# A change to a kernel

A Trainium2 kernel in Tile. Each change is traced through the code before it is run; then its result is given, and at the end why.

## The inputs

From the reference program:

~~~python
D_MODEL = 1024
BATCH = 1
SEQ = 512
DEPTH = 1
DEC_BATCH = 8
DEC_SEQ = 4
PAST_LEN = 256
PAGE_SIZE = 128
A_GROUPS = ((128, 1), (512, 4), (2048, 16))
A_HEADS_PER_GROUP = 4
A_HEADS = 12
A_HEAD_DIM = 128
A_WIDTH = A_HEADS * A_HEAD_DIM
A_OUT = A_HEADS_PER_GROUP * A_HEAD_DIM
A_BLOCK = 128
G_HEADS = 8
G_DK = 128
G_DV = 128
G_QK = G_HEADS * G_DK
G_V = G_HEADS * G_DV
G_CONV_CH = 2 * G_QK + G_V
G_CONV = 4
G_CHUNK = 64
N_BRANCH = 2
D_FF = 2816
NORM_EPS = 1e-6
IN_SIZES = (A_WIDTH, A_WIDTH, A_WIDTH, G_CONV_CH, G_V, G_HEADS, G_HEADS, N_BRANCH * D_MODEL)
IN_WIDTH = 3 * A_WIDTH + G_CONV_CH + G_V + 2 * G_HEADS + N_BRANCH * D_MODEL
kernel_name = 'hybrid_dilated_attn_gated_deltanet_step'
_drawn_inputs = setup_inputs
def setup_inputs(seed: int = 0) -> dict:
    key = jax.random.key(seed)
    ks = jax.random.split(key, 24)
    f32 = jnp.float32
    nrm = lambda k, shape, scale: jax.random.normal(k, shape, f32) * scale
    gain = lambda k, shape: 1.0 + 0.02 * jax.random.normal(k, shape, f32)
    wins = [min(w, PAST_LEN) for (w, _) in A_GROUPS]
    kv_shape = lambda wb: (DEPTH, DEC_BATCH, wb, 2, A_HEADS_PER_GROUP, A_HEAD_DIM)
    dt = jnp.exp(jax.random.uniform(ks[14], (DEPTH, G_HEADS), f32, math.log(1e-3), math.log(0.1)))
    return {
        'x_prompt': nrm(ks[0], (BATCH, SEQ, D_MODEL), 1.0),
        'x_sample': nrm(ks[1], (DEC_BATCH, DEC_SEQ, D_MODEL), 1.0),
        'cache_kv_w128': nrm(ks[2], kv_shape(wins[0]), 1.0),
        'cache_kv_w512': nrm(ks[3], kv_shape(wins[1]), 1.0),
        'cache_kv_w2048': nrm(ks[4], kv_shape(wins[2]), 1.0),
        'state_conv': nrm(ks[5], (DEPTH, DEC_BATCH, G_CONV - 1, G_CONV_CH), 1.0),
        'state_ssm': nrm(ks[6], (DEPTH, DEC_BATCH, G_HEADS, G_DK, G_DV), 0.1),
        'norm_ffn1': gain(ks[7], (DEPTH, D_MODEL)),
        'w_ffn1_gu': nrm(ks[8], (DEPTH, D_MODEL, 2 * D_FF), D_MODEL ** -0.5),
        'w_ffn1_down': nrm(ks[9], (DEPTH, D_FF, D_MODEL), D_FF ** -0.5),
        'norm_mix': gain(ks[10], (DEPTH, D_MODEL)),
        'w_in': nrm(ks[11], (DEPTH, D_MODEL, IN_WIDTH), D_MODEL ** -0.5),
        'conv_w': nrm(ks[12], (DEPTH, G_CONV, G_CONV_CH), G_CONV ** -0.5),
        'gdn_a_log': jnp.log(jax.random.uniform(ks[13], (DEPTH, G_HEADS), f32, 1.0, 16.0)),
        'gdn_dt_bias': dt + jnp.log(-jnp.expm1(-dt)),
        'gdn_norm': gain(ks[15], (DEPTH, G_DV)),
        'w_proj_a': nrm(ks[16], (DEPTH, A_OUT, D_MODEL), A_OUT ** -0.5),
        'w_proj_b': nrm(ks[17], (DEPTH, G_V, D_MODEL), G_V ** -0.5),
        'w_out': nrm(ks[18], (DEPTH, D_MODEL, D_MODEL), D_MODEL ** -0.5),
        'norm_ffn2': gain(ks[19], (DEPTH, D_MODEL)),
        'w_ffn2_gu': nrm(ks[20], (DEPTH, D_MODEL, 2 * D_FF), D_MODEL ** -0.5),
        'w_ffn2_down': nrm(ks[21], (DEPTH, D_FF, D_MODEL), D_FF ** -0.5),
        'norm_out': gain(ks[22], (D_MODEL,)),
    }
def setup_inputs(seed=0):
    import zlib
    import numpy as np
    out = dict(_drawn_inputs(seed))
    spreads = {}
    factors = {'norm_ffn1': 4.404,
     'gdn_norm': 47.125,
     'norm_ffn2': 7.503,
     'norm_out': 7.927,
     'cache_kv_w128': 6.884,
     'cache_kv_w512': 3.975,
     'cache_kv_w2048': 3.232}
    for name, (base, spread) in spreads.items():
        noise = np.random.default_rng([zlib.crc32(name.encode()), seed]).standard_normal(out[name].shape)
        drawn = base * np.exp(spread * noise) if base else spread * noise
        out[name] = __import__('jax').numpy.asarray(drawn.astype(out[name].dtype))
    for name, factor in factors.items():
        out[name] = (out[name] * factor).astype(out[name].dtype)
    return out
~~~

## The kernel

This version passes the check below. Parts that the changes do not touch are left out, as marked.

~~~python
import math
from contextlib import ExitStack
import ml_dtypes
import numpy as np
import concourse.bass as bass
import concourse.tile as tile
from concourse import mybir
F32 = mybir.dt.float32
F32R = mybir.dt.float32r
I32 = mybir.dt.int32
AF = mybir.ActivationFunctionType
ALU = mybir.AluOpType
AX = mybir.AxisListType
P = 128
DM = 1024
KT = 8
NPR = 512
NSA = 32
NT = 544
NH = 272
FT = 22
FB = 11
EPS = 1e-6
NEG = -1.0e30
SCALE = 128.0 ** -0.5
SLOPES = [2.0 ** (-8.0 * (i + 1) / 12.0) for i in range(12)]
DIL = (1, 4, 16)
GRP = 4
CHUNK = 8
RING = 4096
C_KA, C_VA, C_QKV, C_Z, C_B, C_A, C_GATE = 1536, 3072, 4608, 7680, 8704, 8712, 8720
CFG = dict(S=62, S2=4, G=4, G2=8, RAW=2, U3=3, H=10, HM=4, LA=4, LAG=4.0, SLACK=0.0, BANKS=3, PRE=3, LOV=("pa", "pb"), CV=0, WARM=4, EP=8, DUE=2, RES=0, RQ="gpsimd")
MIX_ORDER = [("p", 0), ("p", 1), ("a", 0), ("p", 2), ("a", 1), ("p", 3), ("a", 2), ("a", 3), ("p", 4), ("a", 4), ("p", 5), ("a", 5)]
MIX_ORDER += [("p", 6), ("a", 6), ("p", 7), ("a", 7), ("a", 8), ("a", 9), ("a", 10), ("a", 11)]
MIX_ORDER += [("z", n) for n in range(6)] + [("t", n) for n in range(4)] + [("z", n) for n in (6, 7)]
class Meter:
    def __init__(self, nc):
        self.t = dict.fromkeys(("vector", "scalar", "gpsimd", "tensor", "sync", "dma"), 0.0)
        self.ready, self.used = {}, {}
        self.step_end = 0.0
        for n in ("vector", "scalar", "gpsimd", "tensor", "sync"):
            setattr(self, n, Metered(self, getattr(nc, n), n))
    def note(self, eng, op, args, kw):
# ... lines 44 to 51 left out
        psum = any(a.space == bass.MemoryType.PSUM for a in ins)
        name = lambda a: a.tensor.name
        z = (0.0, eng)
        hold = [self.used.get(name(a), z) for a in outs]
# ... lines 56 to 84 left out
    def lag(src, dst):
        if src == dst:
            return {"vector": 0.13, "gpsimd": 0.06}.get(src, 0.0)
        if src == "tensor":
            return 0.2
        return 0.25 if dst == "tensor" else 0.14
    def when(self, a):
        return self.ready[a.tensor.name][0] + 0.25
class Metered:
    def __init__(self, meter, eng, name):
        self.meter, self.eng, self.name = meter, eng, name
    def __getattr__(self, op):
        f = getattr(self.eng, op)
        def call(*args, **kw):
            r = f(*args, **kw)
            self.meter.note(self.name, op, args, kw)
            return r
        return call
class Plan:
    def __init__(self):
        self.tiles = []
        self.ids = {}
    def tid(self, mat, k, c0):
        key = (mat, k, c0)
        if key not in self.ids:
            self.ids[key] = len(self.tiles)
            self.tiles.append(key)
        return self.ids[key]
    def col(self, mat, ks, c0):
        return [self.tid(mat, k, c0) for k in ks]
def stagger(n, tail, head=0):
    out = [(i, h) for h in range(2) for i in range(head)]
    for i in range(head, n - tail):
        out += [(i, 0), (i, 1)]
    out += [(i, h) for h in range(2) for i in range(n - tail, n)]
    return out
# ... lines 121 to 123 left out
    def ffn(which):
        gu, dn = f"w_ffn{which}_gu", f"w_ffn{which}_down"
        for b in range(2):
            order = stagger(FB, 0, 2 if b == 0 else 0) if (which, b) != (1, 0) else stagger(FB, 2, 2)
            for f, h in order:
                f += b * FB
                units.append(("g", which, f, h, pl.col(gu, range(KT), f * P)))
                units.append(("u", which, f, h, pl.col(gu, range(KT), (FT + f) * P)))
            for n, h in stagger(KT, 0 if b == 0 else 2 if which == 1 else 4):
                units.append(("d", which, b, n, h, pl.col(dn, range(b * FB, b * FB + FB), n * P)))
    def gates(n):
        for ab in range(2):
            for h in range(2):
                units.append(("gate", n, ab, h, pl.col("w_in", range(KT), C_GATE + ab * 1024 + n * P)))
# ... lines 138 to 172 left out
    same = blk4[:, None] == blk4[None, :]
# ... lines 174 to 201 left out
    at = np.concatenate(t0 + [t1, t2, ts], 1)
    eye32 = np.repeat(np.eye(32, dtype=np.float32).reshape(4, 256), 32, 0)
    return np.ascontiguousarray(mats), at.astype(ml_dtypes.bfloat16), np.ascontiguousarray(eye32)
def layer(tc, A):
    nc = tc.nc
    pl, units = make_plan()
    with ExitStack() as ctx:
        ctx.enter_context(tc.manual_schedule())
        cp = ctx.enter_context(tc.tile_pool(name="cp", bufs=1))
        sp = ctx.enter_context(tc.tile_pool(name="sp", bufs=1))
        pp = ctx.enter_context(tc.tile_pool(name="pp", bufs=1, space=bass.MemoryType.PSUM))
        dp = ctx.enter_context(tc.tile_pool(name="dp", bufs=1, space=bass.MemoryType.DRAM))
        b = Builder(tc, nc, A, pl, units, cp, sp, pp, dp)
        b.build()
        b.phase.close()
class Builder:
    def __init__(self, tc, nc, A, pl, units, cp, sp, pp, dp):
        self.tc, self.nc, self.A, self.pl, self.units = tc, Meter(nc), A, pl, units
# ... lines 220 to 232 left out
        self.live = 0
# ... lines 234 to 236 left out
    def room(self, keeps):
        return max([v for v in self.rest.values() if keeps or v < 16], default=0)
    def need(self, n, keeps=False, room=None, spare=0):
        while self.live + n + (self.room(keeps) if room is None else room) + spare > CFG["S"]:
            yield "w"
        self.live += n
    def until(self, ok):
        k = 0
        while not ok():
            assert k < 20000 and self.side, self.stuck()
            self.force()
            k += 1
    def reserve(self, n):
        self.until(lambda: self.live + n + self.room(True) <= CFG["S"])
        self.live += n
    def free(self, n):
        self.live -= n
    def enter_phase(self, name):
        self.phase.close()
        self.phase = ExitStack()
        self.mp = self.phase.enter_context(self.tc.tile_pool(name=name, bufs=1))
    def nm(self, s):
        self.uid += 1
        return f"{s}_{self.uid}"
    def S(self, shape=(P, NT), dt=F32, name="s"):
        return self.sp.tile(list(shape), dt, tag="S", name=self.nm(name), bufs=CFG["S"])
    def S2(self, i, shape=(P, NT), dt=F32, name="s2"):
        return self.T(shape, dt, "S2", CFG["S2"], name) if i < CFG["S2"] else self.S(shape, dt, name)
    def ring(self, tag, bufs, t):
        names = self.rings.setdefault((id(self.phase), tag), [])
        names.append(t.tensor.name)
        if len(names) > bufs and names[-1 - bufs] in self.nc.used:
            self.nc.used[names[-1]] = self.nc.used[names[-1 - bufs]]
        return t
    def T(self, shape, dt=F32, tag="tiny", bufs=8, name=None):
        return self.ring(tag, bufs, self.mp.tile(list(shape), dt, tag=tag, name=self.nm(name or tag), bufs=bufs))
    def H(self, dt=F32):
        return self.T([P, NH], dt, "H", CFG["HM"] if self.in_mix else CFG["H"])
    def M(self, shape, dt=F32, name="m"):
        n = self.nm(name)
        return self.mp.tile(list(shape), dt, tag=n, name=n)
    def M4(self, name, shape, dt=F32):
        return self.T(shape, dt, name, 1)
    def U3(self, shape, dt=F32, name="u3"):
        return self.T(shape, dt, "U3", CFG["U3"], name)
    def C(self, shape, dt=F32, name="c"):
        n = self.nm(name)
        return self.cp.tile(list(shape), dt, tag=n, name=n)
    def mm_ps(self):
        self.nps += 1
        if not self.in_mix and self.nps % 8 > 2:
            return self.sd_ps()
        return self.ring("mm", 3, self.pp.tile([P, 512], F32, tag="mm", name=self.nm("mm"), bufs=3))
    def sd_ps(self):
        t = self.ring("sd", 5, self.pp.tile([P, 512], F32, tag="sd", name=self.nm("sd"), bufs=5))
        self.banks.append(t.tensor.name)
        return t
    def D(self, shape, name="d"):
        n = self.nm(name)
        return self.dp.tile(list(shape), F32, tag=n, name=n)
    def tt(self, out, a, b, op, eng=None):
        return (eng or self.nc.vector).tensor_tensor(out, a, b, op=op)
    def ts(self, out, a, s1, s2, op0, op1=None, eng=None):
        kw = {} if op1 is None else {"op1": op1}
        return (eng or self.nc.vector).tensor_scalar(out, a, s1, s2, op0=op0, **kw)
    def stt(self, out, a, s, b, op0, op1, eng=None):
        return (eng or self.nc.vector).scalar_tensor_tensor(out, a, s, b, op0=op0, op1=op1)
    def dma(self, out, a):
        return self.nc.sync.dma_start(out, a)
    def act(self, out, a, f, **kw):
        return self.nc.scalar.activation(out, a, f, **kw)
    def mm(self, out, lhsT, rhs, start=True, stop=True):
        return self.nc.tensor.matmul(out, lhsT, rhs, start=start, stop=stop)
    def tr(self, out, a):
        n = a.shape[0]
        return self.nc.tensor.transpose(out, a, self.ident[:n, :n])
    def rsqrt(self, out, v, tmp, steps):
        oi, vi = out.bitcast(I32), v.bitcast(I32)
        self.ts(oi, vi, 1, None, ALU.logical_shift_right)
        self.ts(oi, oi, -1, 0x5F1FFFF9, ALU.mult, ALU.add)
        for k in range(steps):
            a, b = (-0.703952253, 0.703952253 * 2.38924456) if k == 0 else (-0.5, 1.5)
            self.tt(tmp, out, out, ALU.mult)
            self.stt(tmp, tmp, a, v, ALU.mult, ALU.mult)
            self.stt(out, tmp, b, out, ALU.add, ALU.mult)
    def load_raw(self, upto):
        nch = self.A["in_W_dram"].shape[0]
        while self.next_raw <= min(upto, nch - 1):
            c = self.next_raw
            pool, tag, bufs = self.sp, "raw", CFG["RAW"]
            if c % 3 == 2 and not self.in_mix and c * CHUNK // GRP not in self.resident:
                pool, tag, bufs = self.mp, "raw2", 1
            r = self.ring(tag, bufs, pool.tile([P, CHUNK * P], F32, tag=tag, name=self.nm("raw"), bufs=bufs))
            getattr(self.nc, CFG["RQ"] if self.in_mix else "sync").dma_start(r, self.A["in_W_dram"][c])
            self.raws[c] = r
            self.next_raw += 1
    def plan_groups(self):
        self.last_use, self.resident = {}, set()
        first_pa = next(i for i, u in enumerate(self.units) if u[0] == "pa")
        first_ba = next(i for i, u in enumerate(self.units) if u[0] == "ba")
        for i, u in enumerate(self.units):
            for t in u[-1]:
                self.last_use[t // GRP] = i
                if first_ba <= i < first_pa:
                    self.resident.add(t // GRP)
        self.held = {"G": [], "G2": []}
    def split_next(self, ui, pool=None):
        k = self.next_group
        c = k * GRP // CHUNK
        for tag, bufs in (("G2", CFG["G2"]), ("G", CFG["G"])):
            if tag == "G2" and (k in self.resident or self.in_mix):
                continue
            self.held[tag] = [g for g in self.held[tag] if self.last_use[g] >= ui]
# ... lines 350 to 356 left out
        src = self.raws[c][:, o:o + GRP * P]
        mem = self.mp if tag == "G2" else self.sp
        t = self.ring(tag, bufs, mem.tile([P, 2, GRP * P], F32R, tag=tag, name=self.nm("G"), bufs=bufs))
        self.act(t[:, 0, :], src, AF.Copy)
# ... lines 361 to 368 left out
    def w(self, i):
        t = self.groups[i // GRP]
        o = (i % GRP) * P
        return t[:, 0, o:o + P], t[:, 1, o:o + P]
    def prefetch(self, ui):
        last = max(self.units[ui][-1]) // GRP
        while self.next_group <= last:
            ok = self.split_next(ui)
            assert ok, ("weights", ui, self.units[ui][0], self.held)
        ng = -(-len(self.pl.tiles) // GRP)
        self.top = max(self.top, last)
        while ui >= 3 and self.next_group <= min(self.top + CFG["LA"], ng - 1):
            if not self.split_next(ui, True if ui < CFG["EP"] else None):
                break
    def split(self, hi, lo, src, eng=None):
        self.act(hi, src, AF.Copy)
        self.tt(lo, src, hi, ALU.subtract, eng)
    def build(self):
        nc, A = self.nc, self.A
# ... lines 388 to 394 left out
        def load_x(h, ns):
            s = self.sl(h)
            for n in ns:
                (nc.gpsimd if (n, h) == (1, 0) else nc.sync).dma_start(self.x[n][:, s], A["in_x_dram"][:, n, s])
# ... lines 399 to 405 left out
        for _ in range(CFG["WARM"]):
# ... lines 407 to 419 left out
        def seq(f, h, after):
            for n in range(KT):
                f(n, h)
                for pool in after.get(n, ()):
                    self.split_next(0, pool)
# ... lines 425 to 435 left out
    def sl(self, h):
        return slice(h * NH, (h + 1) * NH)
    def norm_acc(self, n, h):
# ... lines 439 to 442 left out
        else:
# ... lines 444 to 447 left out
            else:
                self.tt(self.acc[h][0], self.acc[h][0], q, ALU.add, self.nc.gpsimd)
        if self.last:
            self.act(self.x[n][:, s], self.x[n][:, s], AF.Copy, scale=self.wn[3][:, n:n + 1])
    def xw_tile(self, n, h, which):
        s = self.sl(h)
        if n == 0 and h == 0 and which:
            self.xn = []
        if len(self.xn) == n:
            self.xn.append((self.S(dt=F32R, name="xh"), self.S(dt=F32R, name="xl")))
        hi, lo = self.xn[n]
        w = self.wn[which][:, n:n + 1]
        self.act(hi[:, s], self.x[n][:, s], AF.Copy, scale=w)
        self.stt(lo[:, s], self.x[n][:, s], w, hi[:, s], ALU.mult, ALU.subtract)
    def norm_fin(self, h):
        ps = self.mm_ps()[:, :NH]
        acc = self.acc[h]
        for i, a in enumerate(acc):
            self.mm(ps, self.ones, a, i == 0, i == len(acc) - 1)
        self.acc[h] = None
        v, t = self.H(), self.H()
        self.r[h] = self.sp.tile([P, NH], F32, tag="r", name=self.nm("r"), bufs=2)
        self.ts(v, ps, 1.0 / DM, EPS, ALU.mult, ALU.add)
        self.rsqrt(self.r[h], v, t, 2)
        if self.last:
            self.store_y(h)
    def store_y(self, h):
        s = self.sl(h)
        for n in range(KT):
            f = self.H()
            self.tt(f, self.x[n][:, s], self.R(h), ALU.mult, self.nc.gpsimd if n % 3 == 2 else None)
            (self.nc.scalar if n % 2 and h else self.nc.sync).dma_start(self.A["out_y"][:, n, s], f)
    def unit(self, wids, rhs, h, w=NH):
# ... lines 481 to 492 left out
    def spawn(self, gen, after=None, eng="tensor"):
        self.side.append([gen, 0.0 if after is None else self.nc.when(after), eng])
    def step(self, g):
# ... lines 496 to 502 left out
        g[1], g[2] = m.step_end, "tensor"
        if wait in ("vector", "scalar", "gpsimd"):
            g[2] = wait
        elif wait == "w":
# ... lines 507 to 523 left out
    def psum_used(self):
        self.banks = [b for b in self.banks[-8:]]
        return [self.nc.used.get(b, (0.0, ""))[0] for b in self.banks]
    def force(self):
        g = min(self.side, key=lambda g: g[1])
        self.nc.t["tensor"] = max(self.nc.t["tensor"], g[1])
        self.side.remove(g)
        self.side.append(g)
        self.step(g)
    def stuck(self):
        return [(g[0].gi_code.co_name, g[0].gi_frame.f_lineno, g[1]) for g in self.side], self.live, self.busy, self.heads
    def drain_side(self):
        self.until(lambda: not self.side)
# ... lines 537 to 554 left out
    def run_d(self):
        for h in list(self.due):
            self.due[h] -= 1
            if self.due[h] <= 0:
                self.norm_due(h)
    def norm_due(self, h):
        if h in self.due:
            del self.due[h]
            self.norm_fin(h)
    def R(self, h):
        self.norm_due(h)
        return self.r[h]
    def u_g(self, which, f, h, wids):
        ps = self.unit(wids, self.xn, h)
        def evac():
            self.gr, self.gt = self.H(), self.H()
            self.tt(self.gr, ps, self.R(h), ALU.mult)
            self.act(self.gt, self.gr, AF.Tanh, scale=0.5)
        return evac
    def u_u(self, which, f, h, wids):
        pu, s = self.unit(wids, self.xn, h), self.sl(h)
        def evac():
            if f not in self.h:
                self.h[f] = tuple(self.S2(2 * (f % FB) + k, dt=F32R, name="hh") for k in range(2))
            hi, lo = self.h[f]
            g, t = self.gr, self.gt
            self.stt(t, t, 1.0, g, ALU.add, ALU.mult)
            self.tt(t, t, self.R(h), ALU.mult)
            self.tt(t, t, pu, ALU.mult)
            self.split(hi[:, s], lo[:, s], t)
        return evac
    def after_x(self, n, h, which):
        self.last = which == 3
        self.norm_acc(n, h)
        if which < 3:
            self.xw_tile(n, h, which)
        if n == KT - 1:
            self.due[h] = 1 if self.last else CFG["DUE"]
    def u_d(self, which, b, n, h, wids):
        s = self.sl(h)
        ps = self.unit(wids, [self.h[f] for f in range(b * FB, b * FB + FB)], h)
        def evac():
            self.stt(self.x[n][:, s], ps, 0.25, self.x[n][:, s], ALU.mult, ALU.add)
            if b == 1:
                self.after_x(n, h, 1 if which == 1 else 3)
                if (n, h) == (KT - 1, 1):
                    self.h = {}
                    if which == 1:
                        self.enter_mix()
                    else:
                        self.norm_due(1)
        return evac
    def enter_mix(self):
        nc, A = self.nc, self.A
        self.xd = self.D([P, KT, NT], "xd")
        for n in range(KT):
            self.dma(self.xd[:, n, :], self.x[n])
        self.x = None
        self.enter_phase("mix")
        self.in_mix = True
        self.live = 16 + 1 + 2
        self.bas = self.S(name="bas")
        self.busy.add("gating")
        self.scat = self.M([P, 2, 3, P], name="scat")
        self.smp = self.M([P, 3, 4, 3, NSA], name="smp")
        self.convout = self.M([P, 24, 27], name="convout")
        self.dma(self.convout, A["in_convst_dram"])
        self.qd = self.D([4, 3, 3, P, NPR], "qd")
        self.od = self.D([8, P, NPR], "od")
        self.ods = self.D([2, P, P], "ods")
        self.oBs, self.heads, self.ob = [], set(), {}
        self.oad = self.D([4, P, NPR], "oad")
        self.hd = {}
        self.gates = {}
        self.rest, self.convs, self.turns = {}, [0, 0], [0, 0]
        self.inv_done = 0
        self.sample_done = self.slots_done = 0
        self.smo = self.M([P, P], name="smo")
        at = self.M([P, 1056], mybir.dt.bfloat16, name="at")
        self.dma(at, A["in_at_dram"])
        self.t0, self.t12, self.tsm = at[:, 0:256], [at[:, 256:384], at[:, 384:512]], at[:, 512:1056]
    def u_ba(self, h, wids):
        ps = self.unit(wids, self.xn, h)
        def evac():
            self.tt(self.bas[:40, self.sl(h)], ps[:40], self.R(h)[:40], ALU.mult)
            if h == 1:
                self.spawn(self.gating(), self.bas)
        return evac
    def u_z(self, n, h, wids):
        if h == 0:
            self.z_load(n)
            if n + 1 < 8 and n != 5:
                self.z_load(n + 1)
        ps, s = self.unit(wids, self.xn, h), self.sl(h)
        def evac():
            if h == 0:
                self.oBs.append((self.S(dt=F32R, name="oh"), self.S(dt=F32R, name="ol")))
            z, t = self.H(), self.H()
            self.tt(z, ps, self.R(h), ALU.mult)
            self.act(t, z, AF.Tanh, scale=0.5)
            self.spawn(self.z_fin(n, h, z, t), t, "vector")
        return evac
    def z_fin(self, n, h, z, t):
        s = self.sl(h)
        self.stt(z, t, 1.0, z, ALU.add, ALU.mult)
        self.tt(z, z, self.ob[n][:, s], ALU.mult)
        yield "scalar"
        hi, lo = self.oBs[n]
        self.act(hi[:, s], z, AF.Copy)
        yield "vector"
        self.tt(lo[:, s], z, hi[:, s], ALU.subtract)
        if h == 1:
            del self.ob[n]
            self.free(1)
    def z_load(self, n):
        if n in self.ob:
            return
        self.until(lambda: {n // 2, ("s", n // 4)} <= self.heads)
        self.reserve(3)
        self.ob[n] = t = self.S(name="ob")
        self.dma(t[:, :NPR], self.od[n])
        self.dma(t[:, NPR:NT], self.ods[n // 4, :, (n % 4) * 32:(n % 4) * 32 + 32])
    def fin_a(self):
# ... lines 678 to 680 left out
        for j in range(4):
            yield from self.need(3, True)
            t = self.S([P, NPR], name="oA")
            self.dma(t, self.oad[j])
# ... lines 685 to 695 left out
    def u_gdn(self, hd, t, h, wids):
        nc = self.nc
        ps = self.unit(wids, self.xn, h)
        def evac():
            ct = t * 8 + hd
            if h == 0:
                self.until(lambda: self.convs[1] - self.convs[0] < 2 + CFG["CV"])
                self.U = self.U3([P, 571], name="U")
                U = self.U
                nc.vector.memset(U[:, 0:3], 0.0)
                us = U[:, 515:571].rearrange("p (b s) -> p b s", s=7)
                nc.vector.tensor_copy(us[:, :, 0:3], self.convout[:, ct, 3:27].rearrange("p (b s) -> p b s", s=3))
                self.tt(U[:, 3:275], ps, self.R(h), ALU.mult)
                return
            U = self.U
            us = U[:, 515:571].rearrange("p (b s) -> p b s", s=7)
            self.tt(U[:, 275:515], ps[:, :240], self.R(h)[:, :240], ALU.mult)
            b4 = lambda a: a.rearrange("p (b s) -> p b s", s=4)
            self.tt(us[:, :, 3:7], b4(ps[:, 240:272]), b4(self.R(h)[:, 240:272]), ALU.mult)
            self.spawn(self.conv(U, hd, t, self.convs[1]))
            self.convs[1] += 1
        return evac
    def conv(self, U, hd, t, turn):
# ... lines 719 to 753 left out
        if t == 2:
            if hd % 2 == 1:
                self.rest[hd - 1] = 16
                self.spawn(self.gdn_pair(hd - 1))
            if hd % 4 == 3:
                self.spawn(self.gdn_sample(hd // 4), self.scat)
    def gating(self):
        nc, A = self.nc, self.A
# ... lines 762 to 768 left out
        LB, LA = self.M([P, 34], name="LB"), self.M([P, 34], name="LA")
        v = ps[:, :160].rearrange("p (c h) -> p h c", c=4)
        nc.vector.tensor_copy(LB[:, :32].rearrange("p (h c) -> p h c", c=4), v[:, 0:8, :])
        nc.vector.tensor_copy(LA[:, :32].rearrange("p (h c) -> p h c", c=4), v[:, 32:40, :])
        bas = self.bas = None
        self.free(1)
        sf = sd.rearrange("h t -> (h t)")
        for k, L in ((0, LB), (1, LA)):
            self.dma(L[:, 32:34], sf[k * 256:(k + 1) * 256].rearrange("(g r) -> r g", g=2))
        yield LA
        c34 = lambda n: self.M([P, 34], name=n)
        self.beta = c34("beta")
        self.act(self.beta, LB, AF.Tanh, scale=0.5)
        self.ts(self.beta, self.beta, 0.5, 0.5, ALU.mult, ALU.add)
        xx, e, d, z, p = (self.T([P, 34], F32, "g34", 6) for _ in range(5))
        self.tt(xx, LA, self.dtb, ALU.add)
        self.act(e, xx, AF.Abs)
        self.act(e, e, AF.Exp, scale=-1.0)
        ea = self.T([P, 34], F32, "g34", 6)
        self.act(ea, self.alog, AF.Exp)
        self.ts(d, e, 2.0, None, ALU.add)
        nc.vector.reciprocal(d, d)
        self.tt(z, e, d, ALU.mult)
        self.tt(d, z, z, ALU.mult)
        self.ts(p, d, 1.0 / 21, None, ALU.mult)
        for k in range(9, 0, -1):
            self.stt(p, p, 1.0 / (2 * k + 1), d, ALU.add, ALU.mult)
        self.stt(p, p, 1.0, z, ALU.add, ALU.mult)
        self.ts(xx, xx, 0.0, None, ALU.max)
        self.stt(p, p, 2.0, xx, ALU.mult, ALU.add)
        g = c34("g")
        self.stt(g, ea, -1.0, p, ALU.mult, ALU.mult)
        yield
        ps = self.sd_ps()
        self.mm(ps[:, 0:32], self.tri, g[:, 0:32])
        self.mm(ps[:, 32:34], self.tri_s, g[:, 32:34])
        self.mm(ps[:, 64:96], self.ones, g[:, 0:32])
# ... lines 806 to 826 left out
        self.gtd = self.D([34, P], "gtd")
        self.dma(self.gtd, gt)
        self.busy.discard("gating")
    def bcast_rows(self, out, r0, n):
        src = self.gtd[r0:r0 + n, :].rearrange("a b -> (a b)").rearrange("(o f) -> o f", o=1)
        self.dma(out, src.to_broadcast([P, n * P]))
    def token_norms(self, ss, k, cols, bk):
        w = 2 * k
        s2 = ss.rearrange("p a b -> p (a b)")
        v, r, t = (self.T([P, 16], F32, "nrm", 16)[:, :w] for _ in range(3))
        self.ts(v, s2, EPS, None, ALU.add)
        self.rsqrt(r, v, t, 3)
        rq, c0, c1, ki = (self.T([P, 8], F32, "nrmk", 16)[:, :k] for _ in range(4))
        self.ts(rq, r[:, 0:k], SCALE, None, ALU.mult)
        self.tt(c0, r[:, k:w], r[:, k:w], ALU.mult)
        self.tt(c0, c0, self.beta[:, cols], ALU.mult)
        self.tt(c1, c0, self.e2[:, cols], ALU.mult)
        self.tt(ki, v[:, k:w], r[:, k:w], ALU.mult)
        return rq, c0, c1, ki
    def gdn_pair(self, h0):
        nc, A = self.nc, self.A
        H = [h0, h0 + 1]
        pg = nc.gpsimd
        cols = slice(h0 * 4, h0 * 4 + 8)
        St = self.T([P, 2, P], F32, "St", 2)
        kq = lambda h, c: self.hd[h]["kq"][c // 2][:, :, (c % 2) * P:(c % 2) * P + P]
        R = {}
        while "gating" in self.busy:
            yield "w"
        yield from self.need(10, room=max(6, self.room(False)))
        self.rest[h0] = 6
        for h in H:
            R[h] = self.S([P, 4, P], name="R")
            self.bcast_rows(R[h].rearrange("p c f -> p (c f)"), h * 4, 4)
        ss = self.T([P, 2, 8], F32, "ss", 2)
        kn, vk = {}, {}
        for i, h in enumerate(H):
            kn[h], vk[h] = self.S([P, 4, P], name="kn"), self.S([P, 4, P], name="vk")
            for c in range(4):
# ... lines 866 to 870 left out
                j1, j2 = (self.T([P, P], F32, "junk", 4) for _ in range(2))
                self.act(j1, ps[:, 2 * P:3 * P], AF.Square, accum_out=ss[:, 0, col:col + 1])
                self.act(j2, ps[:, 0:P], AF.Square, accum_out=ss[:, 1, col:col + 1])
                nc.vector.tensor_copy(kn[h][:, c, :], ps[:, 0:P])
                nc.vector.tensor_copy(vk[h][:, c, :], ps[:, P:2 * P])
                if c % 2:
                    yield
            self.hd[h]["v"] = None
            self.free(1)
        yield
        rq, c0, c1, ki = self.token_norms(ss, 8, cols, None)
        yield
        bc = lambda a: a.unsqueeze(2).to_broadcast([P, 4, P])
        for i, h in enumerate(H):
            self.tt(vk[h], vk[h], bc(ki[:, i * 4:i * 4 + 4]), ALU.mult, pg)
            self.tt(kn[h], kn[h], bc(c1[:, i * 4:i * 4 + 4]), ALU.mult, pg)
            for c in range(4):
                k = h * 4 + c
                self.stt(R[h][:, c, :], R[h][:, c, :], self.gc[:, k:k + 1], self.negm, ALU.subtract, ALU.add)
            self.act(R[h], R[h], AF.Exp)
        yield
        B, AT = {}, {}
        ud = self.D([2, 4, 4, 32, 32], "ud")
        for i, h in enumerate(H):
            B[h], AT[h] = self.S([P, 4, P], name="B"), self.S([P, 4, P], name="A")
            for c2 in range(2):
# ... lines 897 to 900 left out
                for cc in range(2):
                    c = c2 * 2 + cc
                    k = i * 4 + c
                    for dst, o in ((B[h], 0), (AT[h], P)):
                        self.stt(dst[:, c, :], ps[:, cc * 256 + o:cc * 256 + o + P], c0[:, k:k + 1], R[h][:, c, :], ALU.mult, ALU.mult)
                yield
            for bl in range(4):
# ... lines 908 to 934 left out
        yield from self.need(6, room=0)
        self.rest[h0] = 0
        Y = {}
# ... lines 938 to 969 left out
        lo, up = slice(0, 64), slice(64, P)
        q8 = lambda a: a.rearrange("p (i c f) -> p i c f", i=2, f=64)
        for i, h in enumerate(H):
            for c in range(4):
                self.mm(q8(ps[up])[:, i, c], B[h][:, c, up], X[h][:, c, lo])
        X = Pm = None
        Q = self.S([P, 512], name="Q")
# ... lines 977 to 980 left out
            for c in range(4):
                self.mm(q8(ps[lo])[:, i, c], q8(Q[up])[:, i, c], Y[h][up, c, up])
        for i, h in enumerate(H):
            self.tt(Y[h][lo, :, up], Y[h][lo, :, up], q8(ps[lo])[:, i], ALU.subtract)
        yield
        Q = None
        self.busy.discard("lev")
        self.free(6)
        o = vk
        os = self.T([P, 8], F32, "os", 2)
        for c in range(4):
            r0 = self.T([P, 2, P], F32, "r0", 3)
            if c:
                ps = self.sd_ps()
                for i, h in enumerate(H):
                    self.mm(ps[:, i * P:(i + 1) * P], kq(h, c)[:, 0, :], St[:, h - h0, :])
                for i, h in enumerate(H):
                    k = h * 4 + c
                    self.stt(r0[:, i, :], ps[:, i * P:(i + 1) * P], self.neg_eg[:, k:k + 1], vk[h][:, c, :], ALU.mult, ALU.add)
# ... lines 1000 to 1012 left out
            for i, h in enumerate(H):
# ... lines 1014 to 1022 left out
                kk = i * 4 + c
                j1 = self.T([P, P], F32, "junk", 4)
                self.act(j1, o[h][:, c, :], AF.Square, scale=rq[:, kk:kk + 1], accum_out=os[:, kk:kk + 1])
            yield
        self.free(6)
        yield from self.need(2, room=0)
        for h in H:
            self.dma(A["out_ssm_p"][h], St[:, h - h0, :])
        yield
        f = self.head_norm(os, rq, 8)
        yield
        for i, h in enumerate(H):
            for c in range(4):
                self.act(o[h][:, c, :], o[h][:, c, :], AF.Copy, scale=f[:, i * 4 + c:i * 4 + c + 1])
        yield
        for i, h in enumerate(H):
            ps = self.sd_ps()
            for c in range(4):
                self.tr(ps[:, c * P:(c + 1) * P], o[h][:, c, :])
            ot = self.S([P, NPR], name="ot")
            self.act(ot, ps, AF.Copy, scale=self.gn)
            self.dma(self.od[h], ot)
            self.hd[h]["kq"] = None
        self.free(2 + 2 + 4)
        self.heads.add(h0 // 2)
        del self.rest[h0]
    def head_norm(self, os, rq, k):
        v, r, t = (self.T([P, 16], F32, "nrm", 16)[:, :k] for _ in range(3))
        self.ts(v, os[:, :k], 1.0 / P, EPS, ALU.mult, ALU.add)
        self.rsqrt(r, v, t, 3)
        f = self.T([P, 8], F32, "nrmk", 16)[:, :k]
        self.tt(f, r, rq, ALU.mult)
        return f
    def stack(self, a, parts):
        hl = [self.T([P, P], F32R, "junk", 4) for _ in range(2)]
        self.split(hl[0], hl[1], a)
        d = self.D([2, 4, 32, P], "stk")
        for k in range(2):
            self.dma(d[k].rearrange("h r c -> (h r) c"), hl[k].bitcast(F32))
        t = self.S([P, 4, P], name="stk")
        for n, k in enumerate(parts):
            self.dma(t[n * 32:n * 32 + 32], d[k].rearrange("h r c -> r h c"))
        return t
    def gdn_sample(self, hg):
        nc, A = self.nc, self.A
        pg = nc.gpsimd
        kc, qc, vc = self.scat[:, hg, 1, :], self.scat[:, hg, 0, :], self.scat[:, hg, 2, :]
        col = 32 + hg
        g1 = slice(col, col + 1)
        while self.busy & {"sample", "gating"}:
            yield "w"
        self.busy.add("sample")
        R = self.T([P, P], F32, "sR", 1)
# ... lines 1076 to 1078 left out
        self.tr(ps[:, P:2 * P], vc)
        self.tr(ps[:, 2 * P:3 * P], qc)
        ss = self.T([P, 2, 1], F32, "sss", 1)
        j1, j2 = (self.T([P, P], F32, "junk", 4) for _ in range(2))
        self.act(j1, ps[:, 2 * P:3 * P], AF.Square, accum_out=ss[:, 0, :])
        self.act(j2, ps[:, 0:P], AF.Square, accum_out=ss[:, 1, :])
        kv = self.T([P, 2, P], F32, "skv", 1)
        nc.vector.tensor_copy(kv.rearrange("p a b -> p (a b)"), ps[:, 0:256])
        yield
        rq, c0, c1, ki = self.token_norms(ss, 1, g1, None)
        yield
        self.ts(kv[:, 1, :], kv[:, 1, :], ki, None, ALU.mult)
        self.stt(R, R, self.gc[:, g1], self.neg_s, ALU.subtract, ALU.add)
        self.act(R, R, AF.Exp)
        yield
        ps = self.sd_ps()
        self.mm(ps[:, 0:P], kc, kc)
        self.mm(ps[:, P:2 * P], kc, qc)
        BA = self.T([P, 2, P], F32, "sBA", 1)
        self.stt(BA, ps[:, :256].rearrange("p (a f) -> p a f", a=2), c0, R.unsqueeze(1).to_broadcast([P, 2, P]), ALU.mult, ALU.mult)
        sneg = self.T([P, P], F32, "junk", 4)
        self.tt(sneg, self.ones, self.ident, ALU.subtract)
        self.tt(BA[:, 0, :], BA[:, 0, :], sneg, ALU.mult)
        def load(b):
            t = self.S([P, 4, P], name="st")
            self.dma(t.rearrange("p a b -> p (a b)"), A["in_ssm_dram"][hg, b])
            return t
        yield from self.need(6, spare=CFG["RES"])
        sts = [load(b) for b in range(3)]
        mk = [self.S([P, 4, P], name="mk") for _ in range(2)]
# ... lines 1109 to 1126 left out
        mk = base = None
        self.ts(kv[:, 0, :], kv[:, 0, :], c1, None, ALU.mult)
        ks = self.stack(kv[:, 0, :], (0, 0, 1, 1))
        yield
        r0, z, t = (self.T([P, P], F32, "srz", 3) for _ in range(3))
        qs = self.T([P, P], F32, "sqs", 1)
        self.stt(r0, pk[:, P:2 * P], self.neg_eg[:, g1], kv[:, 1, :], ALU.mult, ALU.add)
        self.act(qs, pk[:, 0:P], AF.Copy, scale=self.eg[:, g1])
        yield
        cur = r0
        for it in range(3):
            pz = self.sd_ps()
            self.mm(pz[:, :P], BA[:, 0, :], cur)
            self.tt(z, r0, pz[:, :P], ALU.subtract)
            cur = z
            yield
        po = self.sd_ps()
        self.mm(po[:, :P], BA[:, 1, :], z)
        zs = self.stack(z, (0, 1, 0, 1))
        o = self.T([P, P], F32, "srz", 3)
        self.tt(o, qs, po[:, :P], ALU.add)
        os = self.T([P, 8], F32, "os", 2)
        j1 = self.T([P, P], F32, "junk", 4)
        self.act(j1, o, AF.Square, scale=rq, accum_out=os[:, 0:1])
        f = self.head_norm(os, rq, 1)
        self.act(o, o, AF.Copy, scale=f)
        yield
        pt = self.sd_ps()
        self.tr(pt[:, :P], o)
        ot = self.T([P, P], F32, "junk", 4)
        self.act(ot, pt[:, :P], AF.Copy, scale=self.gn)
        self.dma(self.ods[hg], ot)
        self.heads.add(("s", hg))
        yield zs
        kf = self.S([P, 4, P], F32R, name="kf")
        pg.tensor_copy(kf, ks)
        ks = None
        todo = [(hh, u) for hh in range(4) for u in range(2)]
        part = lambda a, hh, u: a[hg, 4 * u:4 * u + 4, :, hh * P:hh * P + P].rearrange("b p f -> p b f")
        def load2(hh, u):
            t = self.S([P, 4, P], name="st")
            self.dma(t, part(A["in_ssm_dram"], hh, u))
            return t
        def mask(hh, u):
            t = self.S([P, 4, P], F32R, name="zm")
            self.tt(t, zs[:, hh:hh + 1, :].to_broadcast([P, 4, P]), self.mb[:, 4 * u:4 * u + 4].unsqueeze(2).to_broadcast([P, 4, P]), ALU.mult, pg)
            return t
        sts, zm = [load2(*todo[0])], mask(*todo[0])
# ... lines 1175 to 1192 left out
        nc, A = self.nc, self.A
        ps = self.unit(wids, self.xn, h)
        def evac():
            if h == 0:
                self.until(lambda: self.turns[1] - self.turns[0] < 2)
                self.av = self.S([P, 4, P], name="av")
            lo, w = (0, NH) if h == 0 else (NH, 240)
            r = self.R(h)[:, :w]
            if g == 0:
                self.tt(self.av.rearrange("p a b -> p (a b)")[:, lo:lo + w], ps[:, :w], r, ALU.mult)
            else:
                rn = lambda a: a.rearrange("p (n r) -> p r n", r=4)
                self.tt(self.av[:, :, lo // 4:(lo + w) // 4], rn(ps[:, :w]), rn(r), ALU.mult)
            if h == 0:
                return
            self.tt(self.smp[:, t, j, g, :], ps[:, 240:272], self.R(h)[:, 240:272], ALU.mult)
            hd = 4 * g + j
            av = self.av
            if t < 2:
                self.dma(self.qd[j, t, g].rearrange("p (r n) -> p r n", r=4), av)
            else:
                no = self.turns[1]
                self.turns[1] += 1
                def turn():
                    while self.turns[0] < no:
                        yield "w"
                    pt, vn = self.sd_ps(), self.S([P, NPR], name="vn")
                    for c in range(4):
                        self.tr(pt[:, c * P:(c + 1) * P], av[:, c, :])
                    self.act(vn, pt, AF.Copy)
                    self.dma(self.qd[j, 2, g], vn)
                    self.turns[0] += 1
                    if g == 2:
                        self.spawn(self.attn_slot(j))
                        self.spawn(self.attn_sample(j))
                self.spawn(turn(), av)
            if t:
                self.dma(A["out_kv"][t - 1, hd].rearrange("p (r n) -> p r n", r=4), av)
            if (j, g, t) == (3, 2, 2):
                self.dma(A["out_conv"], self.convout)
                self.dma(A["out_smp"], self.smp.rearrange("p t j g k -> p (t j g k)"))
                self.spawn(self.fin_a())
        return evac
    def attn_slot(self, j):
        nc = self.nc
        pg = nc.gpsimd
        yield from self.need(9, spare=CFG["RES"])
        def load(t, g):
            a = self.S([P, NPR], name="qkv")
            self.dma(a, self.qd[j, t, g])
            return a
# ... lines 1244 to 1281 left out
        X = self.T([P, 2, 2, 2, 4], F32, "ast", 2)
# ... lines 1283 to 1320 left out
        def turn(blocks):
            ps, pT = self.sd_ps(), self.S([P, 4, P], name="pT")
            for n, (s, e, u) in enumerate(blocks):
                self.tr(ps[:, bl(n)], s[:, e, bl(u)])
            n = len(blocks) * P
            self.act(pT.rearrange("p a b -> p (a b)")[:, :n], ps[:, :n], AF.Copy)
            return pT
        order = [(i, kt) for i in range(4) for kt in (i - 1, i) if kt >= 0]
        at = lambda i, kt: (s0[i // 2], i % 2, 1 - i + kt)
# ... lines 1330 to 1354 left out
        nc, A = self.nc, self.A
# ... lines 1356 to 1363 left out
        def load():
            if todo:
                kv, g, i = todo.pop(0)
                t = self.S([P, 512], name="cache")
                self.dma(t, A[f"in_{kv}c{g}_dram"][j, i])
                q.append(t)
        for _ in range(CFG["PRE"]):
# ... lines 1371 to 1382 left out
        pa = self.sd_ps()
# ... lines 1384 to 1393 left out
        pb = self.sd_ps()
# ... lines 1395 to 1442 left out
        os = self.S([P, 2, P], name="os")
# ... lines 1444 to 1457 left out
    def u_gate(self, n, ab, h, wids):
        ps = self.unit(wids, self.xn, h)
        def evac():
            if h == 0:
                if self.in_mix:
                    self.reserve(1)
                self.gates[n, ab] = self.S(name="gate")
            t = self.gates[n, ab][:, self.sl(h)]
            self.tt(t, ps, self.R(h), ALU.mult)
            self.act(t, t, AF.Tanh, scale=0.5)
        return evac
    def u_pa(self, n, h, wids):
        if (n, h) == (0, 0):
            self.drain_side()
            self.enter_phase("f2")
            self.in_mix = False
            self.m = []
        ps = self.unit(wids, self.oAs, h)
        def evac():
            t = self.gates[n, 0][:, self.sl(h)]
            self.stt(t, t, 1.0, ps, ALU.add, ALU.mult)
        return evac
# ... lines 1480 to 1482 left out
        def evac():
            t, t2 = self.gates[n, 0][:, s], self.gates[n, 1][:, s]
            if h == 1:
                del self.gates[n, 0], self.gates[n, 1]
            self.stt(t2, t2, 1.0, ps, ALU.add, ALU.mult)
            self.tt(t, t, t2, ALU.add)
            if h == 0:
                self.m.append(tuple(self.S2(2 * n + k, dt=F32R, name="mh") for k in range(2)))
            hi, lo = self.m[n]
            self.split(hi[:, s], lo[:, s], t)
            if (n, h) == (7, 1):
                self.xn = self.oAs = self.oBs = None
                self.x = [self.S(name="x") for _ in range(KT)]
                for i in range(KT):
                    self.dma(self.x[i], self.xd[:, i, :])
        return evac
    def u_wo(self, n, h, wids):
        s = self.sl(h)
        ps = self.unit(wids, self.m, h)
        def evac():
            self.stt(self.x[n][:, s], ps, 0.5, self.x[n][:, s], ALU.mult, ALU.add)
            self.after_x(n, h, 2)
        return evac
def device_inputs(inp):
# ... lines 1507 to 1510 left out
    pl, _ = make_plan()
    nt = len(pl.tiles)
    nch = -(-nt // CHUNK)
    W = np.zeros((nch, P, CHUNK, P), np.float32)
    mats = {n: np.asarray(inp[n])[0] for n in
            ("w_ffn1_gu", "w_ffn1_down", "w_in", "w_proj_a", "w_proj_b", "w_out", "w_ffn2_gu", "w_ffn2_down")}
    for i, (m, k, c0) in enumerate(pl.tiles):
# ... lines 1518 to 1540 left out
    ss = np.asarray(inp["state_ssm"])[0]
# ... lines 1542 to 1551 left out
OUTS = {
# ... lines 1553 to 1574 left out
def kernel(**inputs):
# ... lines 1576 to 1579 left out
    A = {n: nc.dram_tensor(n, a.shape, mybir.dt.from_np(a.dtype), kind="ExternalInput").ap() for n, a in arrays.items()}
    for i, (n, s) in enumerate(OUTS.items()):
        A[n] = nc.dram_tensor(f"out_{i}_dram", s, F32, kind="ExternalOutput").ap()
# ... lines 1583 to 1588 left out
~~~

## The check

Each version is built for the chip and then run in the instruction-level simulator with its race detector on. The run must end, and the outputs must be finite and agree with the reference within bounds. A version can fail by a data race, a semaphore race, a deadlock, NaN or inf, wrong values, a read of memory that it has not written, or a refusal by the build. The simulator fills memory that was never written with NaN and refuses most reads of bytes that still belong to an earlier tile. Tile gives a tile its slot at its first write; tiles of one tag take their slots in the order in which the code first writes them, while other ready work may be reordered; a deadlock over slots is found when the kernel is built.

## Change 1, to the kernel above

~~~diff
--- before.py
+++ after.py
@@ -29,7 +29,7 @@
 CHUNK = 8
 RING = 4096
 C_KA, C_VA, C_QKV, C_Z, C_B, C_A, C_GATE = 1536, 3072, 4608, 7680, 8704, 8712, 8720
-CFG = dict(S=62, S2=4, G=4, G2=8, RAW=2, U3=3, H=10, HM=4, LA=4, LAG=4.0, SLACK=0.0, BANKS=3, PRE=3, LOV=("pa", "pb"), CV=0, WARM=4, EP=8, DUE=2, RES=0, RQ="gpsimd")
+CFG = dict(S=62, S2=4, G=4, G2=8, RAW=2, U3=3, H=10, HM=6, LA=4, LAG=4.0, SLACK=0.0, BANKS=3, PRE=3, LOV=("pa", "pb"), CV=0, WARM=4, EP=8, DUE=2, RES=0, RQ="gpsimd")
 MIX_ORDER = [("p", 0), ("p", 1), ("a", 0), ("p", 2), ("a", 1), ("p", 3), ("a", 2), ("a", 3), ("p", 4), ("a", 4), ("p", 5), ("a", 5)]
 MIX_ORDER += [("p", 6), ("a", 6), ("p", 7), ("a", 7), ("a", 8), ("a", 9), ("a", 10), ("a", 11)]
 MIX_ORDER += [("z", n) for n in range(6)] + [("t", n) for n in range(4)] + [("z", n) for n in (6, 7)]
@@ -319,6 +319,7 @@
             self.tt(tmp, out, out, ALU.mult)
             self.stt(tmp, tmp, a, v, ALU.mult, ALU.mult)
             self.stt(out, tmp, b, out, ALU.add, ALU.mult)
+            yield "vector"
     def load_raw(self, upto):
         nch = self.A["in_W_dram"].shape[0]
         while self.next_raw <= min(upto, nch - 1):
@@ -468,7 +469,8 @@
         v, t = self.H(), self.H()
         self.r[h] = self.sp.tile([P, NH], F32, tag="r", name=self.nm("r"), bufs=2)
         self.ts(v, ps, 1.0 / DM, EPS, ALU.mult, ALU.add)
-        self.rsqrt(self.r[h], v, t, 2)
+        for _ in self.rsqrt(self.r[h], v, t, 2):
+            pass
         if self.last:
             self.store_y(h)
     def store_y(self, h):
@@ -606,19 +608,19 @@
         return evac
     def enter_mix(self):
         nc, A = self.nc, self.A
+        self.enter_phase("mix")
+        self.convout = self.M([P, 24, 27], name="convout")
+        self.dma(self.convout, A["in_convst_dram"])
         self.xd = self.D([P, KT, NT], "xd")
         for n in range(KT):
             self.dma(self.xd[:, n, :], self.x[n])
         self.x = None
-        self.enter_phase("mix")
         self.in_mix = True
         self.live = 16 + 1 + 2
         self.bas = self.S(name="bas")
         self.busy.add("gating")
         self.scat = self.M([P, 2, 3, P], name="scat")
         self.smp = self.M([P, 3, 4, 3, NSA], name="smp")
-        self.convout = self.M([P, 24, 27], name="convout")
-        self.dma(self.convout, A["in_convst_dram"])
         self.qd = self.D([4, 3, 3, P, NPR], "qd")
         self.od = self.D([8, P, NPR], "od")
         self.ods = self.D([2, P, P], "ods")
@@ -626,7 +628,7 @@
         self.oad = self.D([4, P, NPR], "oad")
         self.hd = {}
         self.gates = {}
-        self.rest, self.convs, self.turns = {}, [0, 0], [0, 0]
+        self.rest, self.convs, self.turns, self.zs = {}, [0, 0], [0, 0], [0, 0]
         self.inv_done = 0
         self.sample_done = self.slots_done = 0
         self.smo = self.M([P, P], name="smo")
@@ -649,6 +651,8 @@
         def evac():
             if h == 0:
                 self.oBs.append((self.S(dt=F32R, name="oh"), self.S(dt=F32R, name="ol")))
+            self.until(lambda: 2 * (self.zs[1] - self.zs[0]) + 2 <= CFG["HM"])
+            self.zs[1] += 1
             z, t = self.H(), self.H()
             self.tt(z, ps, self.R(h), ALU.mult)
             self.act(t, z, AF.Tanh, scale=0.5)
@@ -663,6 +667,7 @@
         self.act(hi[:, s], z, AF.Copy)
         yield "vector"
         self.tt(lo[:, s], z, hi[:, s], ALU.subtract)
+        self.zs[0] += 1
         if h == 1:
             del self.ob[n]
             self.free(1)
@@ -788,11 +793,14 @@
         self.act(ea, self.alog, AF.Exp)
         self.ts(d, e, 2.0, None, ALU.add)
         nc.vector.reciprocal(d, d)
+        yield "vector"
         self.tt(z, e, d, ALU.mult)
         self.tt(d, z, z, ALU.mult)
         self.ts(p, d, 1.0 / 21, None, ALU.mult)
         for k in range(9, 0, -1):
+            yield "vector"
             self.stt(p, p, 1.0 / (2 * k + 1), d, ALU.add, ALU.mult)
+        yield "vector"
         self.stt(p, p, 1.0, z, ALU.add, ALU.mult)
         self.ts(xx, xx, 0.0, None, ALU.max)
         self.stt(p, p, 2.0, xx, ALU.mult, ALU.add)
@@ -833,10 +841,10 @@
     def token_norms(self, ss, k, cols, bk):
         w = 2 * k
         s2 = ss.rearrange("p a b -> p (a b)")
-        v, r, t = (self.T([P, 16], F32, "nrm", 16)[:, :w] for _ in range(3))
+        v, r, t = (self.T([P, 16], F32, "nrm", 24)[:, :w] for _ in range(3))
         self.ts(v, s2, EPS, None, ALU.add)
-        self.rsqrt(r, v, t, 3)
-        rq, c0, c1, ki = (self.T([P, 8], F32, "nrmk", 16)[:, :k] for _ in range(4))
+        yield from self.rsqrt(r, v, t, 3)
+        rq, c0, c1, ki = (self.T([P, 8], F32, "nrmk", 32)[:, :k] for _ in range(4))
         self.ts(rq, r[:, 0:k], SCALE, None, ALU.mult)
         self.tt(c0, r[:, k:w], r[:, k:w], ALU.mult)
         self.tt(c0, c0, self.beta[:, cols], ALU.mult)
@@ -878,7 +886,7 @@
             self.hd[h]["v"] = None
             self.free(1)
         yield
-        rq, c0, c1, ki = self.token_norms(ss, 8, cols, None)
+        rq, c0, c1, ki = yield from self.token_norms(ss, 8, cols, None)
         yield
         bc = lambda a: a.unsqueeze(2).to_broadcast([P, 4, P])
         for i, h in enumerate(H):
@@ -987,7 +995,7 @@
         self.busy.discard("lev")
         self.free(6)
         o = vk
-        os = self.T([P, 8], F32, "os", 2)
+        os = self.T([P, 8], F32, "os", 4)
         for c in range(4):
             r0 = self.T([P, 2, P], F32, "r0", 3)
             if c:
@@ -1029,7 +1037,7 @@
         for h in H:
             self.dma(A["out_ssm_p"][h], St[:, h - h0, :])
         yield
-        f = self.head_norm(os, rq, 8)
+        f = yield from self.head_norm(os, rq, 8)
         yield
         for i, h in enumerate(H):
             for c in range(4):
@@ -1047,10 +1055,10 @@
         self.heads.add(h0 // 2)
         del self.rest[h0]
     def head_norm(self, os, rq, k):
-        v, r, t = (self.T([P, 16], F32, "nrm", 16)[:, :k] for _ in range(3))
+        v, r, t = (self.T([P, 16], F32, "nrm", 24)[:, :k] for _ in range(3))
         self.ts(v, os[:, :k], 1.0 / P, EPS, ALU.mult, ALU.add)
-        self.rsqrt(r, v, t, 3)
-        f = self.T([P, 8], F32, "nrmk", 16)[:, :k]
+        yield from self.rsqrt(r, v, t, 3)
+        f = self.T([P, 8], F32, "nrmk", 32)[:, :k]
         self.tt(f, r, rq, ALU.mult)
         return f
     def stack(self, a, parts):
@@ -1085,7 +1093,7 @@
         kv = self.T([P, 2, P], F32, "skv", 1)
         nc.vector.tensor_copy(kv.rearrange("p a b -> p (a b)"), ps[:, 0:256])
         yield
-        rq, c0, c1, ki = self.token_norms(ss, 1, g1, None)
+        rq, c0, c1, ki = yield from self.token_norms(ss, 1, g1, None)
         yield
         self.ts(kv[:, 1, :], kv[:, 1, :], ki, None, ALU.mult)
         self.stt(R, R, self.gc[:, g1], self.neg_s, ALU.subtract, ALU.add)
@@ -1145,10 +1153,10 @@
         zs = self.stack(z, (0, 1, 0, 1))
         o = self.T([P, P], F32, "srz", 3)
         self.tt(o, qs, po[:, :P], ALU.add)
-        os = self.T([P, 8], F32, "os", 2)
+        os = self.T([P, 8], F32, "os", 4)
         j1 = self.T([P, P], F32, "junk", 4)
         self.act(j1, o, AF.Square, scale=rq, accum_out=os[:, 0:1])
-        f = self.head_norm(os, rq, 1)
+        f = yield from self.head_norm(os, rq, 1)
         self.act(o, o, AF.Copy, scale=f)
         yield
         pt = self.sd_ps()
~~~

### Trace

1. Hunks in order.
- `CFG`: `HM` 4 to 6, tag "H" in the mix pool, tiles [128, 272] fp32.
- `rsqrt` becomes a generator, one `yield "vector"` per Newton step.
- `norm_fin` drains that generator in place.
- `enter_mix`: `enter_phase("mix")` and the `convout` load move ahead of the spill of `self.x` into `xd`.
- `self.zs = [0, 0]` is a new counter pair.
- `u_z` waits on `zs` before taking two "H" tiles; `z_fin` raises `zs[0]`.
- `gating` gains 11 yields in the softplus series (tag "g34").
- `token_norms` and `head_norm` become generators; "nrm" 16 to 24 slots, "nrmk" 16 to 32.
- `gdn_pair` and `gdn_sample` use `yield from`; "os" 2 to 4 slots.

2. Is any call of the new generators left undrained? An undrained `rsqrt` would emit nothing and its output would be read unwritten. The printed callers are `norm_fin` (`for _ in self.rsqrt(...)`: 2 trips, 2 + 6 vector ops, unchanged), `token_norms` and `head_norm` (both `yield from`). Their four printed callers carry `yield from`. `conv`, `attn_slot`, `attn_sample` and `fin_a` are partly left out. `return rq, c0, c1, ki` passes back through `yield from`, so the printed chain is complete.

3. Is `yield "vector"` understood? `step` has `if wait in ("vector", "scalar", "gpsimd"): g[2] = wait`, and `z_fin` already yields it. The value is handled.

4. `enter_mix` order. Does closing the phase first free something the spill reads? `enter_phase` closes only `self.mp`. `xd` comes from `self.dp`. In `u_pb` the x tiles come from `self.S`, pool `sp`; their first allocation in `build` is left out. `load_x` writes `self.x[n]`, and `xn` is also from `self.S`. If the first x tiles lived in the phase pool, the DMA would be traced on tiles of a closed pool. The count `self.live = 16 + 1 + 2` holds 16 `xn` tiles, `bas` and 2 more, and `self.x = None` follows the spill. That reads as x leaving the 62 "S" slots, which is the reason to spill it; x staying out of the count fits either pool, so this is support only.

5. `convout` is written by its DMA before `u_gdn` reads `self.convout[:, ct, 3:27]`; `ct` runs 0 to 23, inside [128, 24, 27]. The sync sequencer may wait for the old pool's tiles to release before this DMA, ahead of the eight spills. Does that release depend on the spills? The old "H", "S2", "G2" and "raw2" tiles are read by instructions traced earlier. "G2" or "raw2" tiles still unread at the switch would have met the same close a few lines later. No cycle forms through x. `in_mix` is still False during these lines, but `M` and `D` do not read it.

6. The `zs` gate by hand, `HM` = 6. Condition: 2·(open) + 2 ≤ 6, so open ≤ 2 before allocation.
- (n=0, h=0): zs = [0,0], 2 ≤ 6, tiles take H numbers 0, 1; zs[1] = 1.
- (0,1): at worst open = 1, 4 ≤ 6, numbers 2, 3.
- (1,0): at worst open = 2, 6 ≤ 6, numbers 4, 5.
- (1,1): open = 3 gives 8 > 6, so `force` runs until one `z_fin` ends.
- Last, (7,1): zs[1] goes 15 to 16 under the same rule.
At most three pairs are open, six slots. Slots come from a free pool, so any finished pair frees two, whichever ends first. `zs[0] += 1` stands after `self.tt(lo[:, s], z, hi[:, s], ALU.subtract)`, the last read of `z`; `t` was last read by the first `stt`. The writer of a new `z` therefore follows, in vector order, the reads that release the slot.

7. Other "H" users in the mix pool: `norm_fin(1)` is due after `enter_mix` and takes `v, t`, both released inside the call, long before the z units. `until` asserts `self.side` is non-empty; whenever the condition fails, three `z_fin` generators are in it, and none waits on a resource. Can `force` inside this evac starve "S"? `oBs` was appended just before, covered by `reserve(3)` in `z_load`; forced `gdn_pair`, `gdn_sample` and `attn_slot` go through `need`. The unit's PSUM tile is an "mm" bank, which side work does not take in the printed lines (`sd_ps`). The gate cannot stall.

8. `gating` yields. "g34" has 6 slots for `xx, e, d, z, p, ea`, all from this generator, so interleaving adds no claimant. Is a PSUM bank held across the new yields? `ps` is last read by the copies into `LB` and `LA`, before `yield LA`. The next `sd_ps()` comes after the series. Readers of `beta`, `gc`, `e2` wait: `while "gating" in self.busy` and `while self.busy & {"sample", "gating"}`. The series k = 9..1 keeps its order on `p`, and Tile tracks each read after write. Values are unchanged.

9. Yields inside `token_norms`. "nrm": three tiles per call, live across 3 yields. Sample work is serialised by "sample". With all four pairs and one sample inside a norm, 5 × 3 = 15 ≤ 24. "nrmk": four per `token_norms` plus `f`, 5 × 5 = 25 ≤ 32. "ss" (2 slots) is read by the first `ts`, before the first new yield, so its life is the same. PSUM: in `gdn_pair` and `gdn_sample` the transposed `ps` is fully read before the `yield` ahead of the call. No bank stays open.

10. Yields inside `head_norm` in `gdn_sample`. `po` is last read by `self.tt(o, qs, po[:, :P], ALU.add)`. `j1` ("junk", 4) is written once and never read; the `hl` tiles are read by DMAs inside `stack`. `o` is "srz", private to the running sample. `zs` here is a local name, distinct from `self.zs`. `os` is read by the first `ts`. "os" has the same 4 slots at both sites. A pair holds it through its chunk loop and until `head_norm` reads it; two such pairs plus one sample make 3 ≤ 4, three make 4.

11. Changed pacing. The extra steps shift when pairs start relative to each other, which touches "St" (2), "r0" (3) and "sd" (5). Entry is gated by `need(10, ...)` and `rest`; `pump` and `step` are partly left out, so the new interleave cannot be run by hand. No new yield sits between a write and the last read of an "sd" tile.

12. Space per partition. "H": 2 × 1088 = 2176 bytes. "nrm": 8 × 64 = 512. "nrmk": 16 × 32 = 512. "os": 2 × 32 = 64. Total 3264 bytes. The standing pool holds "S" 62 × 2176 = 134,912, "raw" 8,192, "G" 16,384, "r" 2,176, together 161,664. The Trainium skill, SBUF — State Buffer, gives about 208 KiB usable, 212,992 bytes, leaving about 51,000 for `cp` and the phase. The FFN phase has "G2" 32,768, "S2" 8,704, "H" 10,880, "raw2" 4,096; that is 56,448, above 51,000, so the usable limit exceeds that figure and 224 KiB (229,376) bounds it. Printed mix tiles total roughly 35,000 to 40,000 with the growth, below the passing FFN phase's 56,448, which fixes the peak.

13. Weighing. No fault is certain on the printed lines. Possible ones, in order: a slot deadlock from the new interleave (step 11), an undrained call in left-out code (step 2), x in a closed pool (step 4). The riskiest new access is the write of a fresh "H" tile while `z_fin` still reads old ones, closed by `self.until(lambda: 2 * (self.zs[1] - self.zs[0]) + 2 <= CFG["HM"])`. The version is expected to pass.

Verdict before the run: it passes the check (chance of passing: 73 in 100).

### Result

The version passed the check.

## Why change 1 passed

A near version deadlocked:

~~~text
DeadlockException: Deadlock detected!
Tile H_2007_12906 (needed by I-12908, InstActivation from kernel.py::99) is waiting for a slot of tag 'H' of pool 'mix' (bufs=4); all of that tag's slots are held by H_1987_12796, H_1994_12850, H_1995_12851, H_2006_12905.
If the tiles on a line above must be live at the same time, raise bufs= for their tag or give some of them another tag.
  line 1588, in kernel: with tile.TileContext(nc) as tc:
~~~

From that version to this one:

~~~diff
--- before.py
+++ after.py
@@ -30,5 +30,5 @@
 RING = 4096
 C_KA, C_VA, C_QKV, C_Z, C_B, C_A, C_GATE = 1536, 3072, 4608, 7680, 8704, 8712, 8720
-CFG = dict(S=62, S2=4, G=4, G2=8, RAW=2, U3=3, H=10, HM=4, LA=4, LAG=4.0, SLACK=0.0, BANKS=3, PRE=3, LOV=("pa", "pb"), CV=0, WARM=4, EP=8, DUE=2, RES=0, RQ="gpsimd")
+CFG = dict(S=62, S2=4, G=4, G2=8, RAW=2, U3=3, H=10, HM=6, LA=4, LAG=4.0, SLACK=0.0, BANKS=3, PRE=3, LOV=("pa", "pb"), CV=0, WARM=4, EP=8, DUE=2, RES=0, RQ="gpsimd")
 MIX_ORDER = [("p", 0), ("p", 1), ("a", 0), ("p", 2), ("a", 1), ("p", 3), ("a", 2), ("a", 3), ("p", 4), ("a", 4), ("p", 5), ("a", 5)]
 MIX_ORDER += [("p", 6), ("a", 6), ("p", 7), ("a", 7), ("a", 8), ("a", 9), ("a", 10), ("a", 11)]
@@ -609,9 +609,11 @@
     def enter_mix(self):
         nc, A = self.nc, self.A
+        self.enter_phase("mix")
+        self.convout = self.M([P, 24, 27], name="convout")
+        self.dma(self.convout, A["in_convst_dram"])
         self.xd = self.D([P, KT, NT], "xd")
         for n in range(KT):
             self.dma(self.xd[:, n, :], self.x[n])
         self.x = None
-        self.enter_phase("mix")
         self.in_mix = True
         self.live = 16 + 1 + 2
@@ -620,6 +622,4 @@
         self.scat = self.M([P, 2, 3, P], name="scat")
         self.smp = self.M([P, 3, 4, 3, NSA], name="smp")
-        self.convout = self.M([P, 24, 27], name="convout")
-        self.dma(self.convout, A["in_convst_dram"])
         self.qd = self.D([4, 3, 3, P, NPR], "qd")
         self.od = self.D([8, P, NPR], "od")
@@ -629,5 +629,5 @@
         self.hd = {}
         self.gates = {}
-        self.rest, self.convs, self.turns = {}, [0, 0], [0, 0]
+        self.rest, self.convs, self.turns, self.zs = {}, [0, 0], [0, 0], [0, 0]
         self.inv_done = 0
         self.sample_done = self.slots_done = 0
@@ -652,4 +652,6 @@
             if h == 0:
                 self.oBs.append((self.S(dt=F32R, name="oh"), self.S(dt=F32R, name="ol")))
+            self.until(lambda: 2 * (self.zs[1] - self.zs[0]) + 2 <= CFG["HM"])
+            self.zs[1] += 1
             z, t = self.H(), self.H()
             self.tt(z, ps, self.R(h), ALU.mult)
@@ -666,4 +668,5 @@
         yield "vector"
         self.tt(lo[:, s], z, hi[:, s], ALU.subtract)
+        self.zs[0] += 1
         if h == 1:
             del self.ob[n]
~~~

Tag "H" in the "mix" pool was the weakest place. Each `u_z` evac takes two tiles, `z, t = self.H(), self.H()`, and hands them to `z_fin`, a side generator that runs later. `t` stays live until the first `stt` of `z_fin`. `z` stays live until `self.tt(lo[:, s], z, hi[:, s], ALU.subtract)`.

The rule comes from the message: live tiles of one tag must fit in `bufs`.

The near version had `HM=4` and no gate. Four tiles held every slot: H_1987, H_1994, H_1995 and H_2006. The activation writing H_2007 waited for a fifth. Likely that is the Tanh into `t`, whose partner `z` is H_2006, with H_1994/H_1995 an untouched pair and H_1987 an older `z`. Their releasing reads were likely traced after the blocked write and stood behind it in the schedule. The message does not name those readers.

The original kernel has the same lines at `HM=4`. No printed line guarded them there, only pacing, and the added yields likely shifted it.

Here `self.until(lambda: 2 * (self.zs[1] - self.zs[0]) + 2 <= CFG["HM"])` admits a new pair only when at most 2 are open. That gives 3 pairs and 6 tiles in 6 slots. `self.zs[0] += 1` follows the last read of `z`. No run of the gate with `HM=4`, or of `HM=6` without the gate, is shown. The reordering in `enter_mix` also differs between the two versions, but it touches no "H" tile.

On a chip. No chip run of this version is shown, and a pass in the simulator leaves that open.

The trace in hindsight. Step 6 decided it: at most three pairs open, six slots, and the counter raised after the last read of `z`. Step 12 says "that is 56,448, above 51,000, so the usable limit exceeds that figure", and that holds. The standing 161,664 plus 56,448 is 218,112 bytes, above the 212,992 that the skill page gives as usable. `sp` and the phase pool are open at once and the build passed, so this build's limit is higher; no printed line tells why. The "G2" size and slot count are printed in `split_next`, but part of its body and most of `__init__` are left out. Step 12 is false in its "roughly 35,000 to 40,000" for the printed mix tiles: at their printed shapes and slot counts they come to about 42,500 bytes, still below 56,448. Steps 2, 4 and 11 rested on left-out lines. The pass, build and simulator together, settles the undrained call, the closed pool, the interleave deadlock and the space.

To carry over. When a change adds yields to generators that are interleaved at build time, count for each shared tag the tiles that can be live across a deferred reader. Then find the line that keeps that count within `bufs` before the next first write.
